# A change to a kernel

A Trainium2 kernel in raw Bass for eight cores. Each change is traced through the code before it is run; then its result is given, and at the end why.

## The inputs

From the reference program:

~~~python
D_MODEL = 2048
BATCH = 1
SEQ = 256
DEPTH = 1
CHUNK = 64
N_META = 16
MIX_DIM = D_MODEL
MLA_HEADS = 8
D_NOPE = 128
D_ROPE = 64
D_QK = D_NOPE + D_ROPE
D_V = 128
Q_RANK = 384
KV_RANK = 512
ROPE_THETA = 10000.0
ATTN_DIM = MLA_HEADS * D_V
Q_BLOCK = 128
CONV_DIM = MIX_DIM - ATTN_DIM
CONV_WIDTH = 3
IN_DIM = Q_RANK + KV_RANK + D_ROPE + 3 * CONV_DIM
PEER_HEADS = 8
N_KEYS = 128
N_EXPERTS = N_KEYS * N_KEYS
D_KEY = 256
D_HALF = D_KEY // 2
PEER_TOPK = 16
PEER_BLOCK = 128
DEEPNORM_ALPHA = (2.0 * DEPTH) ** 0.25
DEEPNORM_BETA = (8.0 * DEPTH) ** -0.25
EPS = 1e-5
NEG_INF = -1e30
kernel_name = "hybrid_mla_shortconv_peer_deepnorm"
_drawn_inputs = setup_inputs
def setup_inputs(seed: int = 0) -> dict:
    key = jax.random.key(seed)
    ks = jax.random.split(key, 24)
    f32 = jnp.float32
    def nrm(k, shape, scale):
        return jax.random.normal(k, shape, f32) * scale
    def gain(k, shape):
        return 1.0 + 0.02 * jax.random.normal(k, shape, f32)
    return {
        "x": nrm(ks[0], (BATCH, SEQ, D_MODEL), 1.0),
        "meta_tokens": nrm(ks[1], (N_META, D_MODEL), 1.0),
        "ln0_g": gain(ks[2], (D_MODEL,)),
        "ln0_b": nrm(ks[3], (D_MODEL,), 0.02),
        "w_in": nrm(ks[4], (DEPTH, D_MODEL, IN_DIM), D_MODEL ** -0.5),
        "q_norm_g": gain(ks[5], (DEPTH, Q_RANK)),
        "kv_norm_g": gain(ks[6], (DEPTH, KV_RANK)),
        "w_uq": nrm(ks[7], (DEPTH, Q_RANK, MLA_HEADS * D_QK), Q_RANK ** -0.5),
        "w_ukv": nrm(ks[8], (DEPTH, KV_RANK, MLA_HEADS * (D_NOPE + D_V)), KV_RANK ** -0.5),
        "conv_w": nrm(ks[9], (DEPTH, CONV_WIDTH, CONV_DIM), CONV_WIDTH ** -0.5),
        "attn_out_g": gain(ks[10], (DEPTH, ATTN_DIM)),
        "conv_out_g": gain(ks[11], (DEPTH, CONV_DIM)),
        "w_o": nrm(ks[12], (DEPTH, MIX_DIM, D_MODEL), MIX_DIM ** -0.5 * DEEPNORM_BETA),
        "ln1_g": gain(ks[13], (DEPTH, D_MODEL)),
        "ln1_b": nrm(ks[14], (DEPTH, D_MODEL), 0.02),
        "peer_w_query": nrm(ks[15], (DEPTH, D_MODEL, PEER_HEADS * D_KEY), D_MODEL ** -0.5),
        "peer_sub_keys": nrm(ks[16], (DEPTH, 2, N_KEYS, D_HALF), D_HALF ** -0.5),
        "peer_u": nrm(ks[17], (DEPTH, N_EXPERTS, D_MODEL), D_MODEL ** -0.5),
        "peer_v": nrm(ks[18], (DEPTH, N_EXPERTS, D_MODEL), DEEPNORM_BETA),
        "ln2_g": gain(ks[19], (DEPTH, D_MODEL)),
        "ln2_b": nrm(ks[20], (DEPTH, D_MODEL), 0.02),
    }
def setup_inputs(seed=0):
    import zlib
    import numpy as np
    out = dict(_drawn_inputs(seed))
    spreads = {}
    factors = {}
    for name, (base, spread) in spreads.items():
        noise = np.random.default_rng([zlib.crc32(name.encode()), seed]).standard_normal(out[name].shape)
        drawn = base * np.exp(spread * noise) if base else spread * noise
        out[name] = __import__('jax').numpy.asarray(drawn.astype(out[name].dtype))
    for name, factor in factors.items():
        out[name] = (out[name] * factor).astype(out[name].dtype)
    return out
~~~

## The kernel

This version passes the check below. Parts that the changes do not touch are left out, as marked.

~~~python
from contextlib import ExitStack
import numpy as np
import concourse.bass as bass
from concourse import mybir
ALU = mybir.AluOpType
ACT = mybir.ActivationFunctionType
AX = mybir.AxisListType
F32 = mybir.dt.float32
U32 = mybir.dt.uint32
P = 128
CORES = 8
D = 2048
KT = D // P
SEQ, META = 256, 16
L = META + SEQ
T = SEQ // CORES
J = P // T
W = D // J
PREV = 2
HEADS, D_NOPE, D_ROPE, D_V = 8, 128, 64, 128
HALF = D_ROPE // 2
D_QK = D_NOPE + D_ROPE
Q_RANK, KV_RANK = 384, 512
QT, KVT = Q_RANK // P, KV_RANK // P
HPG = HEADS // J
CONV_DIM = 1024
CT = CONV_DIM // P
CONV_W = 3
CHUNK = 64
OFF_KR = Q_RANK + KV_RANK
OFF_B = OFF_KR + D_ROPE
OFF_C = OFF_B + CONV_DIM
OFF_H = OFF_C + CONV_DIM
PEER_HEADS, N_KEYS, D_HALF, TOPK = 8, 128, 128, 16
BATCHES = PEER_HEADS // J
TILES = BATCHES * TOPK
ALPHA = 2.0 ** 0.25
EPS = 1e-5
SCALE = float(D_QK) ** -0.5
NEG = -2.0 ** 100
THETA = 10000.0
KEY_TILES = [(0, P), (P, P), (2 * P, META)]
KV_W = KV_RANK + D_ROPE + Q_RANK
RING = 15
BN = 6
class Columns:
    def __init__(self, *fields):
        self.at, self.width = {}, 0
        for name, n in fields:
            self.at[name] = (self.width, n)
            self.width += n
    def cut(self, array, name, parts=P):
        lo, n = self.at[name]
        return array[0:parts, lo:lo + n]
EARLY = Columns(("ident", P), ("same_token", P), ("block_mask", J), ("ln0_gT", KT), ("ln0_bT", KT),
                ("conv_w", CT * CONV_W), ("conv_g", CT))
ROWS = Columns(("ln0_g", W), ("ln0_b", W), ("kv_g", KV_RANK), ("q_g", Q_RANK), ("attn_g", HPG * D_V), ("mask", L),
               ("ln1_g", W), ("ln1_b", W), ("ln2_g", W), ("ln2_b", W))
MIDDLE = Columns(("key_cos", 3 * HALF), ("key_sin", 3 * HALF), ("q_cos", HALF), ("q_sin", HALF),
                 ("iota", TOPK), ("sub_keys", 2 * N_KEYS))
SPREADS = [(lo, min(512, ROWS.width - lo)) for lo in range(0, ROWS.width, 512)]
ROW_PARTS = J * len(SPREADS)
def order_of_tokens(core):
    own = META + core * T
    first = list(range(own - PREV, own + T))
    return first + [p for p in list(range(META, L)) + list(range(META)) if p not in first]
# ... lines 67 to 70 left out
    def tables(positions):
        ang = positions.astype(np.float32)[:, None] * inv[None, :]
        return np.cos(ang), np.sin(ang)
# ... lines 74 to 82 left out
        "mask": np.broadcast_to(mask, (J, L)), "key_cos": key_cos.reshape(P, -1), "key_sin": key_sin.reshape(P, -1),
        "q_cos": q_cos, "q_sin": q_sin, "iota": np.broadcast_to(np.arange(TOPK), (P, TOPK)),
    }
X_ORDER = (2, 0, 1)
STREAM = ([("x", t) for t in X_ORDER]
          + [item for i in range(KT // 2) for item in (("ch", 2 * i), ("ch", 2 * i + 1), ("kvq", i))]
          + [("uq", k) for k in range(QT)] + [("b", k) for k in range(KT // 2)] + [("uk", k) for k in range(2)]
          + [("uv", k) for k in range(2)] + [("wo", k) for k in range(KT)] + [("pq", k) for k in range(KT)])
N_LOADS = len(STREAM)
STREAM += [(kind, g) for g in range(TILES) for kind in ("u", "v")]
PLACE = {item: n for n, item in enumerate(STREAM)}
def build(nc, x_all, early_in, rows_in, middle_in, weights, peer_u, peer_v, out):
    ctx = ExitStack()
    def sb(name, shape, dt=F32):
        return ctx.enter_context(nc.sbuf_tensor(name, shape, dt))
    def sem(name):
        return ctx.enter_context(nc.semaphore(name))
    with ctx:
        ring = sb("ring", [P, RING, D])
        early, middle = sb("early", [P, EARLY.width]), sb("middle", [P, MIDDLE.width])
        rows_sb = sb("rows_sb", [P, ROWS.width])
        hT = sb("hT", [P, KT * L])
        own_h = sb("own_h", [P, W])
        stats, own_stats = sb("stats", [P, 3, J * BN]), sb("own_stats", [P, BN])
        spread_stats = sb("spread_stats", [P, J, BN])
        mv = sb("mv", [P, 4, 2])
        std, rstd = sb("std", [P, 4]), sb("rstd", [P, 1])
        ln0_scale = sb("ln0_scale", [P, 3, 2])
        ones, eps = sb("ones", [P, P]), sb("eps", [P, 1])
        y, tap = sb("y", [P, CT, T]), sb("tap", [P, CT, T])
        square = sb("square", [P, KV_RANK])
        mean_sq = sb("mean_sq", [P, 8])
        rms = sb("rms", [P, 8])
        ckv = sb("ckv", [P, 3, KV_RANK])
# ... lines 117 to 124 left out
        pT, pTm = sb("pT", [P, 2 * HPG * P]), sb("pTm", [META, HPG * P])
        on, mixA = sb("on", [P, HPG, D_V]), sb("mixA", [P, HPG, P])
        bsb, oc, mixC = sb("bsb", [P, CONV_DIM // J]), sb("oc", [P, CT, T]), sb("mixC", [P, CT, T])
        conv_rms = sb("conv_rms", [P, T])
        tv, ti = sb("tv", [P, 2, TOPK]), sb("ti", [P, 2, TOPK], U32)
        tif = sb("tif", [P, 2, TOPK])
        best, bi = sb("best", [P, TOPK]), sb("bi", [P, TOPK], U32)
        bhl, bhlf = sb("bhl", [P, 2, TOPK], U32), sb("bhlf", [P, 2, TOPK])
        key = sb("key", [P, 2, TOPK])
        row_f, rows = sb("row_f", [P, TOPK]), sb("rows", [P, TILES], U32)
        gate, gsum = sb("gate", [P, TOPK]), sb("gsum", [P, 4])
        dot, acted = sb("dot", [P, TILES]), sb("acted", [P, TILES])
        def reuse(buffer, *shapes):
            lo = 0
            for shape in shapes:
                n, names = int(np.prod(shape)), "abc"[:len(shape)]
                yield buffer[:, lo:lo + n].rearrange(f"p ({' '.join(names)}) -> p {' '.join(names)}",
                                                     **dict(zip(names, shape)))
                lo += n
            assert lo <= buffer.shape[1]
        resid, h1, h1_alpha, spread, mixing, sc, sc2, pqT, cand = reuse(
            hT, (W,), (W,), (W,), (J, P), (TILES, T), (2, N_KEYS), (2, N_KEYS), (2, P), (TOPK * TOPK,))
# ... lines 147 to 159 left out
        psum = ctx.enter_context(nc.psum_tensor("psum", [P, 8 * 512], F32))
        ps = [psum[:, b * 512:(b + 1) * 512] for b in range(8)]
        h1_rows = psum[:, 4 * 512:8 * 512]
        ident, same_token = EARLY.cut(early, "ident"), EARLY.cut(early, "same_token")
        landed = [sem(f"landed{s}") for s in range(RING)]
        gathered = [sem(f"gathered{s}") for s in range(RING)]
        early_loaded, rows_loaded, middle_loaded = sem("early_loaded"), sem("rows_loaded"), sem("middle_loaded")
        blocks_made, rows_spread, rows_copied = sem("blocks_made"), sem("rows_spread"), sem("rows_copied")
        used = {kind: sem(f"{kind}_used") for kind in ("ch", "kvq", "uq", "b", "uk", "uv", "wo", "pq", "u", "v")}
        vec_step = sem("vec_step")
        eps_set, var_ready, rooted = sem("eps_set"), sem("var_ready"), sem("rooted")
        ln0_scaled, x_normed_act, x_normed_dve = sem("ln0_scaled"), sem("x_normed_act"), sem("x_normed_dve")
        own_picked, own_ready = sem("own_picked"), sem("own_ready")
        stats_spread, stats_folded = sem("stats_spread"), sem("stats_folded")
# ... lines 174 to 190 left out
                                                                 sem("oc_summed"), sem("mixC_ready"))
        spread_ready = sem("spread_ready")
        h1_ready, h1_turned, h1T_act, h1T_dve, h1_spread = (sem("h1_ready"), sem("h1_turned"), sem("h1T_act"),
                                                            sem("h1T_dve"), sem("h1_spread"))
        pq_copied, pq_turned, pqT_copied, keyed, sc_copied = (sem("pq_copied"), sem("pq_turned"), sem("pqT_copied"),
                                                              sem("keyed"), sem("sc_copied"))
        best_shifted, gate_exped, rows_ready, gated = (sem("best_shifted"), sem("gate_exped"), sem("rows_ready"),
                                                       sem("gated"))
        gelu_done, mixing_ready = sem("gelu_done"), sem("mixing_ready")
        out_ready, stored = sem("out_ready"), sem("stored")
        def slot(kind, k, width=D):
            return ring[:, PLACE[kind, k] % RING, 0:width]
        def wait_landed(eng, kind, k):
            n = PLACE[kind, k]
            if n < N_LOADS:
                eng.wait_ge(landed[n % RING], 16 * (n // RING + 1))
            else:
                loads = len(range(n % RING, N_LOADS, RING))
                eng.wait_ge(gathered[n % RING], 16 * (n // RING + 1 - loads))
        def wait_slot_free(eng, n):
            if n >= RING:
                kind, k = STREAM[n - RING]
                if kind == "x":
                    eng.wait_ge(hT_odd, KT // 2)
                else:
                    eng.wait_ge(used[kind], k + 1)
        spread_banks = (0, 1, 2, 4, 5, 6, 7, 0, 1)
        assert len(spread_banks) == len(SPREADS)
        def ch_part(k, which, g):
            return slot("ch", k).rearrange("p (w g n) -> p w g n", w=2, g=2)[:, which, g]
        def kvq_part(k, lo, n):
            return slot("kvq", k // 2, 2 * KV_W).rearrange("p (k n) -> p k n", k=2)[:, k % 2, lo:lo + n]
        block = ctx.enter_context(nc.Block())
        @block.sync
        def _(sp):
            for n in range(N_LOADS):
                kind, k = STREAM[n]
                wait_slot_free(sp, n)
                if kind == "x":
                    lo, rows_n = KEY_TILES[k]
                    sp.dma_start(ring[0:rows_n, n % RING, :], x_all[lo:lo + rows_n, :]).then_inc(landed[n % RING], 16)
                    if k == X_ORDER[-1]:
                        sp.dma_start(middle[:, :], middle_in[:, :]).then_inc(middle_loaded, 16)
                else:
                    src = weights[kind][k]
                    sp.dma_start(ring[:, n % RING, 0:src.shape[1]], src).then_inc(landed[n % RING], 16)
            sp.wait_ge(out_ready, 1)
            sp.dma_start(out[:, 0:W // 2], resid[:, 0:W // 2]).then_inc(stored, 16)
            sp.wait_ge(stored, 2 * 16)
        @block.gpsimd
        def _(pool):
            pool.wait_ge(early_loaded, 16)
            nc.gpsimd.tensor_copy(row_blocks[:, 0:ROW_PARTS * T].rearrange("p (c t) -> p c t", t=T),
                                  ident[0:ROW_PARTS, 0:ROW_PARTS].unsqueeze(2).to_broadcast([ROW_PARTS, ROW_PARTS, T])
                                  ).then_inc(blocks_made, 1)
            for g in range(TILES):
                if g % TOPK == 0:
                    pool.wait_ge(rows_ready, g // TOPK + 1)
                for kind, table in (("u", peer_u), ("v", peer_v)):
                    n = PLACE[kind, g]
                    wait_slot_free(pool, n)
                    pool.indirect_dma_start(ring[:, n % RING, :], None, table[:, :],
                                            bass.IndirectOffsetOnAxis(ap=rows[:, g:g + 1], axis=0)
                                            ).then_inc(gathered[n % RING], 16)
        @block.tensor
        def _(pe):
            mm = nc.tensor.matmul
            def rows_of(j, n=T):
                return slice(j * n, (j + 1) * n)
            def fold_stats(bank, count):
                pe.wait_ge(stats_spread, count)
                mm(ps[bank][:, 0:J * BN], same_token, spread_stats[:, :, :].rearrange("p j s -> p (j s)"),
                   start=True, stop=True).then_inc(stats_folded, 1)
            def spread_rows(n):
                lo, w = SPREADS[n]
                if spread_banks[n] in spread_banks[:n]:
                    pe.wait_ge(rows_copied, spread_banks.index(spread_banks[n]) + 1)
                mm(ps[spread_banks[n]][:, 0:w], row_blocks[:, n * P:(n + 1) * P], row_chunks[:, 0:w],
                   start=True, stop=True).then_inc(rows_spread, 1)
            pe.wait_ge(early_loaded, 16)
            pe.wait_ge(rows_loaded, 16)
            pe.wait_ge(blocks_made, 1)
# ... lines 273 to 281 left out
            for k in range(KT):
                if k >= 4:
                    pe.wait_ge(hT_even if k % 2 == 0 else hT_odd, (k - 4) // 2 + 1)
                for t, (lo, n) in enumerate(KEY_TILES):
                    last = nc.tensor.transpose(ps[4 + k % 4][:, lo:lo + n], slot("x", t)[0:n, k * P:(k + 1) * P],
                                               ident[0:n, 0:n])
                last.then_inc(h_turned, 1)
            def conv_inputs(k):
                pe.wait_ge(hT_even if k % 2 == 0 else hT_odd, k // 2 + 1)
                wait_landed(pe, "ch", k)
                for which in range(2):
                    for g in range(2):
                        last = mm(ps[which][rows_of(g, 64), :], hT[:, k, 0:64], ch_part(k, which, g),
                                  start=k == 0, stop=k == KT - 1)
                last.then_inc(used["ch"], 1)
            def latent(k):
                wait_landed(pe, "kvq", k // 2)
                for t in range(2):
                    mm(ps[4 + t][:, :], hT[:, k, t * P:(t + 1) * P], kvq_part(k, 0, KV_RANK),
                       start=k == 0, stop=k == KT - 1)
                    last = mm(ps[2][:, t * D_ROPE:(t + 1) * D_ROPE], hT[:, k, t * P:(t + 1) * P],
                              kvq_part(k, KV_RANK, D_ROPE), start=k == 0 and t == 0, stop=k == KT - 1 and t == 1)
                if k == KT - 1:
                    last.then_inc(kv_done, 1)
            def latent_quarters(i):
                first, final = i == 0, i == KT // J - 1
                for what, bank, at, lo, n, tokens in (
                        ("ckv", 6, 0, 0, KV_RANK, slice(L - T, L)),
                        ("q", 7, 0, KV_RANK + D_ROPE, Q_RANK, slice(PREV, PREV + T)),
                        ("kr", 7, Q_RANK, KV_RANK, D_ROPE, slice(L - T, L))):
                    for j in range(J):
                        k = J * i + j
                        last = mm(ps[bank][rows_of(j), at:at + n], hT[:, k, tokens], kvq_part(k, lo, n),
                                  start=first and what != "kr", stop=final and what != "q")
                        if what == "kr" and j % 2 == 1:
                            last.then_inc(used["kvq"], 1)
# ... lines 318 to 328 left out
            def gate_b(i):
                wait_landed(pe, "b", i)
                if i == 0:
                    pe.wait_ge(c_copied, 1)
                w = slot("b", i).rearrange("p (k j n) -> p k j n", k=2, j=J)
                for kk in range(2):
                    k = 2 * i + kk
                    for j in range(J):
                        last = mm(ps[0][rows_of(j), 0:CONV_DIM // J], hT[:, k, PREV:PREV + T], w[:, kk, j],
                                  start=k == 0, stop=k == KT - 1)
                last.then_inc(used["b"], 1)
# ... lines 340 to 437 left out
            def project(n):
                wait_landed(pe, "wo", n)
                for j in range(J):
                    if n < CT:
                        stat = mixC[:, n, :]
                    else:
                        h = n - CT
                        stat = mixA[:, h % HPG, (h // HPG) * T:(h // HPG + 1) * T]
                    last = mm(ps[1][rows_of(j), :], stat, slot("wo", n)[:, j * W:(j + 1) * W],
                              start=False, stop=n == KT - 1)
                last.then_inc(used["wo"], 1)
            pe.wait_ge(av_act, 1)
            pe.wait_ge(av_dve, 1)
            for i in range(HPG):
                for m in range(KVT):
# ... lines 453 to 459 left out
                    if i == HPG - 1 and m % 2 == 1:
                        last.then_inc(used["uv"], 1)
            mm(ps[1][:, :], ident, own_h[:, :], start=True, stop=False)
            pe.wait_ge(mixC_ready, 1)
            project(0)
            project(1)
            pe.wait_ge(o_squared, 1)
            mm(ps[3][:, 0:1], same_token, mean_sq[:, 4:5], start=True, stop=True).then_inc(o_summed, 1)
            project(2)
            project(3)
            pe.wait_ge(o_normed, 1)
            for i in range(HPG):
                last = nc.tensor.transpose(ps[3][:, P + i * P:P + (i + 1) * P], on[:, i, :], ident)
            last.then_inc(o_turned, 1)
            for n in range(4, CT):
                project(n)
            pe.wait_ge(mixA_ready, 1)
            for n in range(CT, KT):
                project(n)
            fold_stats(3, 1)
            pe.wait_ge(h1_ready, 1)
            for m in range(J):
                last = nc.tensor.transpose(ps[2 + m // 2][:, (m % 2) * P:(m % 2 + 1) * P], h1[:, m * P:(m + 1) * P],
                                           ident)
            last.then_inc(h1_turned, 1)
            def query(n):
                wait_landed(pe, "pq", n)
                batch, i = n // (KT // 2), n % (KT // 2)
                w = slot("pq", n).rearrange("p (k j n) -> p k j n", k=2, j=J)
                for kk in range(2):
                    k = 2 * i + kk
                    for j in range(J):
                        last = mm(ps[batch][rows_of(j), 0:2 * D_HALF], h1T[:, k % J, (k // J) * T:(k // J + 1) * T],
                                  w[:, kk, j], start=k == 0, stop=k == KT - 1)
                last.then_inc(used["pq"], 1)
            def turn_query(batch):
                pe.wait_ge(pq_copied, batch + 1)
                if batch:
                    pe.wait_ge(sc_copied, batch)
                for c in range(2):
                    last = nc.tensor.transpose(ps[3][:, c * P:(c + 1) * P], pq[:, c * D_HALF:(c + 1) * D_HALF], ident)
                last.then_inc(pq_turned, 1)
            def score_keys(batch):
                pe.wait_ge(pqT_copied, batch + 1)
                sub = MIDDLE.cut(middle, "sub_keys")
                for c in range(2):
                    last = mm(ps[3][:, (2 + c) * P:(3 + c) * P], pqT[:, c, :], sub[:, c * N_KEYS:(c + 1) * N_KEYS],
                              start=True, stop=True)
                last.then_inc(keyed, 1)
# ... lines 509 to 514 left out
            score_keys(0)
            pe.wait_ge(spread_ready, 1)
            for j in range(J):
                last = mm(ps[4 + j][:, :], spread[:, j, :], h1, start=True, stop=True)
            last.then_inc(h1_spread, 1)
            for n in range(KT // 2 + 1, KT):
                query(n)
            turn_query(1)
            score_keys(1)
            mm(ps[0][:, :], ident, h1_alpha, start=True, stop=False)
            for g in range(TILES):
                pe.wait_ge(mixing_ready, g + 1)
                wait_landed(pe, "v", g)
                for j in range(J):
                    last = mm(ps[0][rows_of(j), :], mixing[:, g, :], slot("v", g)[:, j * W:(j + 1) * W],
                              start=False, stop=g == TILES - 1)
                last.then_inc(used["v"], 1)
            fold_stats(3, 2)
        @block.scalar
        def _(act):
            act.dma_start(early[:, :], early_in[:, :]).then_inc(early_loaded, 16)
            act.dma_start(row_chunks[:, :], rows_in[:, :]).then_inc(rows_loaded, 16)
            def copy_rows(n):
                lo, w = SPREADS[n]
                act.wait_ge(rows_spread, n + 1)
                nc.scalar.copy(rows_sb[:, lo:lo + w], ps[spread_banks[n]][:, 0:w]).then_inc(rows_copied, 1)
            def root(o, mean_square, scale=1.0):
                nc.scalar.activation(o, mean_square, ACT.Sqrt, scale=scale, bias=eps[0:o.shape[0], :]
                                     ).then_inc(rooted, 1)
            def deviation(norm, col, parts=P):
                act.wait_ge(var_ready, norm)
                root(std[0:parts, col:col + 1], mv[0:parts, col, 1:2])
            act.wait_ge(eps_set, 1)
# ... lines 548 to 557 left out
            for k in range(0, KT, 2):
                act.wait_ge(h_turned, k + 1)
                nc.scalar.activation(hT[:, k, :], ps[4 + k % 4][:, 0:L], ACT.Identity, scale=g0[:, k:k + 1],
                                     bias=b0[:, k:k + 1]).then_inc(hT_even, 1)
            def mean_square(src, dim, col, done, parts=P):
                nc.scalar.activation(square[0:parts, 0:src.shape[-1]], src, ACT.Square, scale=float(dim) ** -0.5,
                                     accum_out=mean_sq[0:parts, col:col + 1]).then_inc(done, 1)
            act.wait_ge(used["kvq"], KT // 2)
            nc.scalar.copy(q_part, ps[7][:, 0:Q_RANK + D_ROPE]).then_inc(q_parted, 1)
            nc.scalar.copy(csb, ps[0][:, :]).then_inc(c_copied, 1)
# ... lines 568 to 610 left out
            def queries(batch):
                act.wait_ge(used["pq"], (batch + 1) * KT // 2)
                if batch:
                    act.wait_ge(pq_turned, batch)
                nc.scalar.copy(pq[:, :], ps[batch][:, 0:2 * D_HALF]).then_inc(pq_copied, 1)
                act.wait_ge(pq_turned, batch + 1)
                if batch:
                    act.wait_ge(keyed, batch)
                nc.scalar.copy(pqT, ps[3][:, 0:2 * P].rearrange("p (c n) -> p c n", c=2)
                               ).then_inc(pqT_copied, 1)
            def softmax_gate(batch):
                act.wait_ge(best_shifted, batch + 1)
                nc.scalar.activation(gate[:, :], best[:, :], ACT.Exp, bias=gsum[:, 0:1], scale=1.0,
                                     accum_out=gsum[:, 1:2]).then_inc(gate_exped, 1)
# ... lines 625 to 628 left out
            for g in range(TILES):
                act.wait_ge(used["u"], g + 1)
                nc.scalar.activation(acted[:, g:g + 1], dot[:, g:g + 1], ACT.Gelu).then_inc(gelu_done, 1)
                act.wait_ge(gelu_done, g + 1)
                if g % TOPK == 0:
                    act.wait_ge(gated, g // TOPK + 1)
                nc.scalar.activation(mixing[:, g, :], mixing[:, g, :], ACT.Copy, scale=acted[:, g:g + 1]
                                     ).then_inc(mixing_ready, 1)
            deviation(5, 3)
            act.wait_ge(out_ready, 2)
            act.dma_start(out[:, W // 2:], resid[:, W // 2:]).then_inc(stored, 16)
        @block.vector
        def _(dve):
            steps = [0]
            def step(ins):
                steps[0] += 1
                ins.then_inc(vec_step, 1)
            def settle():
                dve.wait_ge(vec_step, steps[0])
            def link(ins):
                step(ins)
                settle()
            roots = [0]
            def rooted_next():
                roots[0] += 1
                dve.wait_ge(rooted, roots[0])
            def block_stats(src):
                link(nc.vector.bn_stats(own_stats[:, :], src))
                mask = EARLY.cut(early, "block_mask")
                shape = [P, J, BN]
                nc.vector.tensor_tensor(spread_stats[:, :, :], own_stats[:, :].unsqueeze(1).to_broadcast(shape),
                                        mask.unsqueeze(2).to_broadcast(shape), ALU.mult).then_inc(stats_spread, 1)
            def block_norm(o, src, g, b, bank, count, done, pieces=1):
                dve.wait_ge(stats_folded, count)
                nc.vector.bn_aggr(mv[:, 3, :], ps[bank][:, 0:J * BN]).then_inc(var_ready, 1)
                dve.wait_ge(var_ready, 3 + count)
                cuts = [slice(n * W // pieces, (n + 1) * W // pieces) for n in range(pieces)]
                step(nc.vector.scalar_tensor_tensor(out=resid, in0=src, scalar=mv[:, 3, 0:1], in1=g,
                                                    op0=ALU.subtract, op1=ALU.mult))
                rooted_next()
                link(nc.vector.reciprocal(rstd[:, :], std[:, 3:4]))
                for cut in cuts:
                    nc.vector.scalar_tensor_tensor(out=o[:, cut], in0=resid[:, cut], scalar=rstd[:, 0:1], in1=b[:, cut],
                                                   op0=ALU.mult, op1=ALU.add).then_inc(done, 1)
            def row_stats(t):
                n = KEY_TILES[t][1]
                wait_landed(dve, "x", t)
                for c in range(J):
                    step(nc.vector.bn_stats(stats[0:n, t, c * BN:(c + 1) * BN],
                                            slot("x", t)[0:n, c * 512:(c + 1) * 512]))
                settle()
                nc.vector.bn_aggr(mv[0:n, t, :], stats[0:n, t, :]).then_inc(var_ready, 1)
            def row_scale(t):
                n = KEY_TILES[t][1]
                rooted_next()
                link(nc.vector.reciprocal(ln0_scale[0:n, t, 0:1], std[0:n, t:t + 1]))
                if t == 0:
                    nc.vector.tensor_scalar(ln0_scale[:, t, 1:2], mv[:, t, 0:1], ln0_scale[:, t, 0:1], -1.0,
                                            ALU.mult, ALU.mult).then_inc(ln0_scaled, 1)
                else:
                    nc.vector.tensor_scalar(slot("x", t)[0:n], slot("x", t)[0:n], mv[0:n, t, 0:1],
                                            ln0_scale[0:n, t, 0:1], ALU.subtract, ALU.mult).then_inc(x_normed_dve, 1)
            nc.vector.memset(eps[:, :], EPS).then_inc(eps_set, 1)
            nc.vector.memset(ones[:, :], 1.0)
# ... lines 693 to 700 left out
            for k in range(1, KT, 2):
                dve.wait_ge(h_turned, k + 1)
                nc.vector.tensor_scalar(hT[:, k, :], ps[4 + k % 4][:, 0:L], g0[:, k:k + 1], b0[:, k:k + 1],
                                        ALU.mult, ALU.add).then_inc(hT_odd, 1)
            dve.wait_ge(own_picked, 1)
            dve.wait_ge(rows_copied, len(SPREADS))
# ... lines 707 to 725 left out
            def rotate(o, other, src, cos, sin, done):
                lo, hi = slice(0, HALF), slice(HALF, D_ROPE)
                for half, other_half in ((lo, hi), (hi, lo)):
                    step(nc.vector.tensor_tensor(o[..., half], src[..., half], cos, ALU.mult))
                    step(nc.vector.tensor_tensor(other[..., half], src[..., other_half], sin, ALU.mult))
                settle()
                nc.vector.tensor_tensor(o[..., lo], o[..., lo], other[..., lo], ALU.subtract).then_inc(done, 1)
                nc.vector.tensor_tensor(o[..., hi], o[..., hi], other[..., hi], ALU.add).then_inc(done, 1)
            def rotate_keys(t, raw):
                n = KEY_TILES[t][1]
                if t:
                    dve.wait_ge(krot_ready, 2 * t)
                cos, sin = (MIDDLE.cut(middle, name, n)[:, t * HALF:(t + 1) * HALF] for name in ("key_cos", "key_sin"))
                rotate(krot[0:n, t, :], rope_a[0:n, :], raw, cos, sin, krot_ready)
            def rms_norm(o, src, col, gain, done, parts=P):
                rooted_next()
                link(nc.vector.reciprocal(rms[0:parts, col:col + 1], rms[0:parts, col:col + 1]))
                nc.vector.scalar_tensor_tensor(out=o, in0=src, scalar=rms[0:parts, col:col + 1], in1=gain,
                                               op0=ALU.mult, op1=ALU.mult).then_inc(done, 1)
# ... lines 745 to 771 left out
            nc.vector.tensor_copy(qrT[:, :, :], ps[5][0:D_ROPE, 0:HPG * P].rearrange("p (i n) -> p i n", i=HPG)
                                  ).then_inc(qrT_ready, 1)
            dve.wait_ge(used["uk"], 2)
            nc.vector.tensor_copy(qp[:, 1, :], ps[7][:, :]).then_inc(qp_dve, 1)
            dve.wait_ge(qp_turned, 2)
            nc.vector.tensor_copy(qpT[:, :, P:], ps[7][:, :].rearrange("p (m n) -> p m n", m=KVT)).then_inc(qpT_dve, 1)
            for i in range(HPG):
                dve.wait_ge(scored, i + 1)
                link(nc.vector.tensor_tensor(prob[:, i, :], ps[2 + i][:, 0:L], ROWS.cut(rows_sb, "mask"), ALU.add))
                link(nc.vector.tensor_reduce(smx[:, i, 0:1], prob[:, i, :], AX.X, ALU.max))
                nc.vector.tensor_scalar(smx[:, i, 1:2], smx[:, i, 0:1], -SCALE, None, ALU.mult).then_inc(shifted, 1)
            for i in range(HPG):
                dve.wait_ge(exped, i + 1)
# ... lines 785 to 789 left out
            link(nc.vector.tensor_tensor(oc[:, :, :].rearrange("p (j i) t -> p j i t", i=2), bT,
                                         y[:, :, :].rearrange("p (j i) t -> p j i t", i=2), ALU.mult))
            nc.vector.tensor_tensor(tap[:, :, :], oc[:, :, :], oc[:, :, :], ALU.mult).then_inc(oc_squared, 1)
            dve.wait_ge(p_turned, 1)
            nc.vector.tensor_copy(pTm[:, :], ps[5][0:META, 0:HPG * P]).then_inc(pTm_copied, 1)
# ... lines 795 to 804 left out
            link(nc.vector.reciprocal(rms[:, 4:5], rms[:, 4:5]))
            attn_g = ROWS.cut(rows_sb, "attn_g").rearrange("p (i n) -> p i n", i=HPG)
            nc.vector.scalar_tensor_tensor(out=on[:, :, :], in0=ps[2][:, 0:HPG * D_V].rearrange("p (i n) -> p i n", i=HPG),
                                           scalar=rms[:, 4:5], in1=attn_g, op0=ALU.mult, op1=ALU.mult
                                           ).then_inc(o_normed, 1)
            dve.wait_ge(o_turned, 1)
            nc.vector.tensor_copy(mixA[:, :, :], ps[3][:, P:P + HPG * P].rearrange("p (i n) -> p i n", i=HPG)
                                  ).then_inc(mixA_ready, 1)
            dve.wait_ge(used["wo"], KT)
            block_stats(ps[1][:, :])
            block_norm(h1, ps[1][:, :], ROWS.cut(rows_sb, "ln1_g"), ROWS.cut(rows_sb, "ln1_b"), 3, 1, h1_ready)
            dve.wait_ge(h1_ready, 1)
            nc.vector.tensor_tensor(spread, same_token.unsqueeze(1).to_broadcast([P, J, P]),
                                    EARLY.cut(early, "block_mask").unsqueeze(2).to_broadcast([P, J, P]), ALU.mult)
            nc.vector.tensor_scalar(h1_alpha, h1, ALPHA, None, ALU.mult).then_inc(spread_ready, 1)
            dve.wait_ge(h1_turned, 1)
            nc.vector.tensor_copy(h1T[:, 2:4, :], ps[3][:, 0:2 * P].rearrange("p (m n) -> p m n", m=2)
                                  ).then_inc(h1T_dve, 1)
            def top16(values, indices, src, spare):
                link(nc.vector.max(values[:, 0:8], src))
                step(nc.vector.max_index(indices[:, 0:8], values[:, 0:8], src))
                link(nc.vector.match_replace(spare, values[:, 0:8], src, -3.0e38))
                link(nc.vector.max(values[:, 8:16], spare))
                step(nc.vector.max_index(indices[:, 8:16], values[:, 8:16], spare))
            def pick(batch):
                dve.wait_ge(keyed, batch + 1)
                nc.vector.tensor_copy(sc, ps[3][:, 2 * P:4 * P].rearrange("p (c n) -> p c n", c=2)
                                      ).then_inc(sc_copied, 1)
                dve.wait_ge(sc_copied, batch + 1)
                for c in range(2):
                    top16(tv[:, c, :], ti[:, c, :], sc[:, c, :], sc2[:, c, :])
# ... lines 836 to 841 left out
                if batch:
                    dve.wait_ge(gated, batch)
                top16(best[:, :], bi[:, :], cand, cand2)
                settle()
                nc.vector.tensor_scalar(gsum[:, 0:1], best[:, 0:1], -1.0, None, ALU.mult).then_inc(best_shifted, 1)
                step(nc.vector.tensor_scalar(bhl[:, 0, :], bi[:, :], 4, None, ALU.logical_shift_right))
                link(nc.vector.tensor_scalar(bhl[:, 1, :], bi[:, :], TOPK - 1, None, ALU.bitwise_and))
# ... lines 849 to 852 left out
                                             bhlf[:, :, :].rearrange("p c k -> p (c k)").unsqueeze(2).to_broadcast(pairs),
                                             ALU.is_equal))
                for c in range(2):
                    step(nc.vector.tensor_tensor(hot[:, c], hot[:, c], tif[:, c, :].unsqueeze(1).to_broadcast(grid),
                                                 ALU.mult))
                settle()
                link(nc.vector.tensor_reduce(key[:, :, :], hot[:, :, :, :], AX.X, ALU.add))
                link(nc.vector.scalar_tensor_tensor(out=row_f[:, :], in0=key[:, 0, :], scalar=float(N_KEYS),
                                                    in1=key[:, 1, :], op0=ALU.mult, op1=ALU.add))
                nc.vector.tensor_copy(rows[:, batch * TOPK:(batch + 1) * TOPK], row_f[:, :]).then_inc(rows_ready, 1)
                dve.wait_ge(gate_exped, batch + 1)
                link(nc.vector.reciprocal(gsum[:, 2:3], gsum[:, 1:2]))
                link(nc.vector.tensor_scalar(gate[:, :], gate[:, :], gsum[:, 2:3], None, ALU.mult))
                shape = [P, TOPK, T]
                nc.vector.tensor_tensor(mixing[:, batch * TOPK:(batch + 1) * TOPK, :],
                                        same_token[:, 0:T].unsqueeze(1).to_broadcast(shape),
                                        gate[:, :].unsqueeze(2).to_broadcast(shape), ALU.mult).then_inc(gated, 1)
            pick(0)
            pick(1)
            dve.wait_ge(h1_spread, 1)
            for g in range(TILES):
                wait_landed(dve, "u", g)
                nc.vector.scalar_tensor_tensor(out=slot("u", g), in0=slot("u", g), scalar=1.0, in1=h1_rows,
                                               op0=ALU.mult, op1=ALU.mult, accum_out=dot[:, g:g + 1]
                                               ).then_inc(used["u"], 1)
            dve.wait_ge(used["v"], TILES)
            block_stats(ps[0][:, :])
            block_norm(resid, ps[0][:, :], ROWS.cut(rows_sb, "ln2_g"), ROWS.cut(rows_sb, "ln2_b"), 3, 2, out_ready,
                       pieces=2)
def kernel(**inputs):
    import concourse.bacc as bacc
    from concourse.bass_utils import run_bass_kernel_spmd
    a = {name: np.asarray(v) for name, v in inputs.items()}
    w_in, w_uq, w_ukv, w_o, w_pq = (a[n][0] for n in ("w_in", "w_uq", "w_ukv", "w_o", "peer_w_query"))
    def joined(table, names, parts):
        return np.ascontiguousarray(np.concatenate([np.asarray(table[n], np.float32).reshape(parts, -1)
                                                    for n in names], axis=1))
    def everywhere(v):
        return np.broadcast_to(v, (J, v.size))
    def row_chunks(rows):
        padded = np.zeros((J, len(SPREADS), 512), np.float32)
        for c, (lo, w) in enumerate(SPREADS):
            padded[:, c, 0:w] = rows[:, lo:lo + w]
        return np.ascontiguousarray(padded.transpose(1, 0, 2).reshape(ROW_PARTS, 512))
    def k_pairs(w):
        return w.reshape(KT // 2, 2, P, -1).transpose(0, 2, 1, 3).reshape(KT // 2, P, -1)
    kv_cols = np.concatenate([w_in[:, Q_RANK:OFF_KR], w_in[:, OFF_KR:OFF_B], w_in[:, 0:Q_RANK]], axis=1)
    heads = w_ukv.reshape(KV_RANK, HEADS, D_NOPE + D_V)
    uk = heads[:, :, :D_NOPE].transpose(2, 1, 0).reshape(P, 2, -1).transpose(1, 0, 2)
    uv = heads[:, :, D_NOPE:].reshape(2, 2, P, HEADS * D_V).transpose(0, 2, 1, 3).reshape(2, P, -1)
    weights = {
        "ch": w_in[:, OFF_C:].reshape(KT, P, -1), "kvq": k_pairs(kv_cols), "uq": w_uq.reshape(QT, P, -1),
        "b": k_pairs(w_in[:, OFF_B:OFF_C]), "uk": uk, "uv": uv,
        "wo": np.concatenate([w_o[HEADS * D_V:], w_o[:HEADS * D_V]]).reshape(KT, P, -1),
        "pq": np.concatenate([k_pairs(w_pq[:, b * D // 2:(b + 1) * D // 2]) for b in range(BATCHES)]),
    }
    params = {
        "ln0_gT": a["ln0_g"].reshape(KT, P).T, "ln0_bT": a["ln0_b"].reshape(KT, P).T,
        "conv_w": a["conv_w"][0].reshape(CONV_W * CT, P).T, "conv_g": a["conv_out_g"][0].reshape(CT, P).T,
        "kv_g": everywhere(a["kv_norm_g"][0]), "q_g": everywhere(a["q_norm_g"][0]), "attn_g": a["attn_out_g"][0],
        "sub_keys": a["peer_sub_keys"][0].transpose(2, 0, 1), "ln0_g": a["ln0_g"], "ln0_b": a["ln0_b"],
        "ln1_g": a["ln1_g"][0], "ln1_b": a["ln1_b"][0], "ln2_g": a["ln2_g"][0], "ln2_b": a["ln2_b"][0],
    }
    shared = {f"w_{n}": np.ascontiguousarray(w) for n, w in weights.items()}
    shared.update(peer_u=np.ascontiguousarray(a["peer_u"][0]), peer_v=np.ascontiguousarray(a["peer_v"][0]))
    positions = np.concatenate([a["meta_tokens"], a["x"][0]], axis=0)
    maps = []
    for core in range(CORES):
        known = {**constants(core), **params}
        maps.append({
            "x_all": np.ascontiguousarray(positions[order_of_tokens(core)]),
            "early": joined(known, EARLY.at, P), "middle": joined(known, MIDDLE.at, P),
            "rows": row_chunks(joined(known, ROWS.at, J)),
            **shared,
        })
    nc = bacc.Bacc("TRN2", target_bir_lowering=False, num_devices=CORES)
    ap = {n: nc.dram_tensor(f"in_{n}", v.shape, F32, kind="ExternalInput").ap() for n, v in maps[0].items()}
    out = nc.dram_tensor("out", (P, W), F32, kind="ExternalOutput").ap()
    build(nc, ap["x_all"], ap["early"], ap["rows"], ap["middle"],
          {n: ap[f"w_{n}"] for n in weights}, ap["peer_u"], ap["peer_v"], out)
    maps = [{f"in_{n}": v for n, v in m.items()} for m in maps]
    results = run_bass_kernel_spmd(nc, maps, core_ids=list(range(CORES))).results
    parts = [np.asarray(r["out"]).reshape(J, T, W).transpose(1, 0, 2).reshape(T, D) for r in results]
    return np.concatenate(parts, axis=0)[None]
~~~

## The check

Each version is built for the chip and then run in the instruction-level simulator with its race detector on. The run must end, and the outputs must be finite and agree with the reference within bounds. A version can fail by a data race, a semaphore race, a deadlock, NaN or inf, wrong values, a read of memory that it has not written, or a refusal by the build. The simulator fills memory that was never written with NaN and refuses most reads of bytes that still belong to an earlier tile.

## Change 1, to the kernel above

~~~diff
--- before.py
+++ after.py
@@ -43,6 +43,7 @@
 KV_W = KV_RANK + D_ROPE + Q_RANK
 RING = 15
 BN = 6
+HALF_W = W // 2
 class Columns:
     def __init__(self, *fields):
         self.at, self.width = {}, 0
@@ -89,7 +90,7 @@
           + [("uq", k) for k in range(QT)] + [("b", k) for k in range(KT // 2)] + [("uk", k) for k in range(2)]
           + [("uv", k) for k in range(2)] + [("wo", k) for k in range(KT)] + [("pq", k) for k in range(KT)])
 N_LOADS = len(STREAM)
-STREAM += [(kind, g) for g in range(TILES) for kind in ("u", "v")]
+STREAM += [("u", g) for g in range(TILES)] + [("v", g) for g in range(TILES)]
 PLACE = {item: n for n, item in enumerate(STREAM)}
 def build(nc, x_all, early_in, rows_in, middle_in, weights, peer_u, peer_v, out):
     ctx = ExitStack()
@@ -103,8 +104,8 @@
         rows_sb = sb("rows_sb", [P, ROWS.width])
         hT = sb("hT", [P, KT * L])
         own_h = sb("own_h", [P, W])
-        stats, own_stats = sb("stats", [P, 3, J * BN]), sb("own_stats", [P, BN])
-        spread_stats = sb("spread_stats", [P, J, BN])
+        stats, own_stats = sb("stats", [P, 3, J * BN]), sb("own_stats", [P, 2 * BN])
+        spread_stats = sb("spread_stats", [P, J * 2 * BN])
         mv = sb("mv", [P, 4, 2])
         std, rstd = sb("std", [P, 4]), sb("rstd", [P, 1])
         ln0_scale = sb("ln0_scale", [P, 3, 2])
@@ -131,7 +132,7 @@
         best, bi = sb("best", [P, TOPK]), sb("bi", [P, TOPK], U32)
         bhl, bhlf = sb("bhl", [P, 2, TOPK], U32), sb("bhlf", [P, 2, TOPK])
         key = sb("key", [P, 2, TOPK])
-        row_f, rows = sb("row_f", [P, TOPK]), sb("rows", [P, TILES], U32)
+        row_f, rows, last_rows = sb("row_f", [P, TOPK]), sb("rows", [P, TILES], U32), sb("last_rows", [P, 2], U32)
         gate, gsum = sb("gate", [P, TOPK]), sb("gsum", [P, 4])
         dot, acted = sb("dot", [P, TILES]), sb("acted", [P, TILES])
         def reuse(buffer, *shapes):
@@ -197,6 +198,7 @@
         best_shifted, gate_exped, rows_ready, gated = (sem("best_shifted"), sem("gate_exped"), sem("rows_ready"),
                                                        sem("gated"))
         gelu_done, mixing_ready = sem("gelu_done"), sem("mixing_ready")
+        first_half_landed, first_half_done = sem("first_half_landed"), sem("first_half_done")
         out_ready, stored = sem("out_ready"), sem("stored")
         def slot(kind, k, width=D):
             return ring[:, PLACE[kind, k] % RING, 0:width]
@@ -243,24 +245,30 @@
             nc.gpsimd.tensor_copy(row_blocks[:, 0:ROW_PARTS * T].rearrange("p (c t) -> p c t", t=T),
                                   ident[0:ROW_PARTS, 0:ROW_PARTS].unsqueeze(2).to_broadcast([ROW_PARTS, ROW_PARTS, T])
                                   ).then_inc(blocks_made, 1)
-            for g in range(TILES):
-                if g % TOPK == 0:
+            half_rows = peer_v.rearrange("e (h n) -> (e h) n", h=2)
+            for kind, g in STREAM[N_LOADS:]:
+                if kind == "u" and g % TOPK == 0:
                     pool.wait_ge(rows_ready, g // TOPK + 1)
-                for kind, table in (("u", peer_u), ("v", peer_v)):
-                    n = PLACE[kind, g]
-                    wait_slot_free(pool, n)
+                n, table = PLACE[kind, g], peer_u if kind == "u" else peer_v
+                wait_slot_free(pool, n)
+                if (kind, g) != ("v", TILES - 1):
                     pool.indirect_dma_start(ring[:, n % RING, :], None, table[:, :],
                                             bass.IndirectOffsetOnAxis(ap=rows[:, g:g + 1], axis=0)
                                             ).then_inc(gathered[n % RING], 16)
+                else:
+                    for h in range(2):
+                        pool.indirect_dma_start(ring[:, n % RING, h * D // 2:(h + 1) * D // 2], None, half_rows,
+                                                bass.IndirectOffsetOnAxis(ap=last_rows[:, h:h + 1], axis=0)
+                                                ).then_inc(gathered[n % RING] if h else first_half_landed, 16)
         @block.tensor
         def _(pe):
             mm = nc.tensor.matmul
             def rows_of(j, n=T):
                 return slice(j * n, (j + 1) * n)
-            def fold_stats(bank, count):
+            def fold_stats(bank, count, width):
                 pe.wait_ge(stats_spread, count)
-                mm(ps[bank][:, 0:J * BN], same_token, spread_stats[:, :, :].rearrange("p j s -> p (j s)"),
-                   start=True, stop=True).then_inc(stats_folded, 1)
+                mm(ps[bank][:, 0:width], same_token, spread_stats[:, 0:width], start=True, stop=True
+                   ).then_inc(stats_folded, 1)
             def spread_rows(n):
                 lo, w = SPREADS[n]
                 if spread_banks[n] in spread_banks[:n]:
@@ -476,7 +484,7 @@
             pe.wait_ge(mixA_ready, 1)
             for n in range(CT, KT):
                 project(n)
-            fold_stats(3, 1)
+            fold_stats(3, 1, J * BN)
             pe.wait_ge(h1_ready, 1)
             for m in range(J):
                 last = nc.tensor.transpose(ps[2 + m // 2][:, (m % 2) * P:(m % 2 + 1) * P], h1[:, m * P:(m + 1) * P],
@@ -521,15 +529,29 @@
                 query(n)
             turn_query(1)
             score_keys(1)
-            mm(ps[0][:, :], ident, h1_alpha, start=True, stop=False)
-            for g in range(TILES):
+            for h in range(2):
+                mm(ps[h][:, 0:HALF_W], ident, h1_alpha[:, h * HALF_W:(h + 1) * HALF_W], start=True, stop=False)
+            def v_part(g):
+                return slot("v", g).rearrange("p (h j n) -> p j h n", h=2, j=J)
+            for g in range(TILES - 1):
                 pe.wait_ge(mixing_ready, g + 1)
                 wait_landed(pe, "v", g)
-                for j in range(J):
-                    last = mm(ps[0][rows_of(j), :], mixing[:, g, :], slot("v", g)[:, j * W:(j + 1) * W],
-                              start=False, stop=g == TILES - 1)
+                for h in range(2):
+                    for j in range(J):
+                        last = mm(ps[h][rows_of(j), 0:HALF_W], mixing[:, g, :], v_part(g)[:, j, h],
+                                  start=False, stop=False)
                 last.then_inc(used["v"], 1)
-            fold_stats(3, 2)
+            g = TILES - 1
+            pe.wait_ge(mixing_ready, g + 1)
+            pe.wait_ge(first_half_landed, 16)
+            for j in range(J):
+                last = mm(ps[0][rows_of(j), 0:HALF_W], mixing[:, g, :], v_part(g)[:, j, 0], start=False, stop=True)
+            last.then_inc(first_half_done, 1)
+            wait_landed(pe, "v", g)
+            for j in range(J):
+                last = mm(ps[1][rows_of(j), 0:HALF_W], mixing[:, g, :], v_part(g)[:, j, 1], start=False, stop=True)
+            last.then_inc(used["v"], 1)
+            fold_stats(3, 2, J * 2 * BN)
         @block.scalar
         def _(act):
             act.dma_start(early[:, :], early_in[:, :]).then_inc(early_loaded, 16)
@@ -652,18 +674,21 @@
             def rooted_next():
                 roots[0] += 1
                 dve.wait_ge(rooted, roots[0])
-            def block_stats(src):
-                link(nc.vector.bn_stats(own_stats[:, :], src))
+            def spread_own(width):
                 mask = EARLY.cut(early, "block_mask")
-                shape = [P, J, BN]
-                nc.vector.tensor_tensor(spread_stats[:, :, :], own_stats[:, :].unsqueeze(1).to_broadcast(shape),
+                shape = [P, J, width]
+                nc.vector.tensor_tensor(spread_stats[:, 0:J * width].rearrange("p (j s) -> p j s", j=J),
+                                        own_stats[:, 0:width].unsqueeze(1).to_broadcast(shape),
                                         mask.unsqueeze(2).to_broadcast(shape), ALU.mult).then_inc(stats_spread, 1)
-            def block_norm(o, src, g, b, bank, count, done, pieces=1):
+            def block_norm(o, src, g, b, bank, count, done, width, pieces=1):
                 dve.wait_ge(stats_folded, count)
-                nc.vector.bn_aggr(mv[:, 3, :], ps[bank][:, 0:J * BN]).then_inc(var_ready, 1)
+                nc.vector.bn_aggr(mv[:, 3, :], ps[bank][:, 0:J * width]).then_inc(var_ready, 1)
                 dve.wait_ge(var_ready, 3 + count)
                 cuts = [slice(n * W // pieces, (n + 1) * W // pieces) for n in range(pieces)]
-                step(nc.vector.scalar_tensor_tensor(out=resid, in0=src, scalar=mv[:, 3, 0:1], in1=g,
+                centred, gain = resid, g
+                if pieces > 1:
+                    centred, gain = (a.rearrange("p (h n) -> p h n", h=pieces) for a in (resid, g))
+                step(nc.vector.scalar_tensor_tensor(out=centred, in0=src, scalar=mv[:, 3, 0:1], in1=gain,
                                                     op0=ALU.subtract, op1=ALU.mult))
                 rooted_next()
                 link(nc.vector.reciprocal(rstd[:, :], std[:, 3:4]))
@@ -811,8 +836,9 @@
             nc.vector.tensor_copy(mixA[:, :, :], ps[3][:, P:P + HPG * P].rearrange("p (i n) -> p i n", i=HPG)
                                   ).then_inc(mixA_ready, 1)
             dve.wait_ge(used["wo"], KT)
-            block_stats(ps[1][:, :])
-            block_norm(h1, ps[1][:, :], ROWS.cut(rows_sb, "ln1_g"), ROWS.cut(rows_sb, "ln1_b"), 3, 1, h1_ready)
+            link(nc.vector.bn_stats(own_stats[:, 0:BN], ps[1][:, :]))
+            spread_own(BN)
+            block_norm(h1, ps[1][:, :], ROWS.cut(rows_sb, "ln1_g"), ROWS.cut(rows_sb, "ln1_b"), 3, 1, h1_ready, BN)
             dve.wait_ge(h1_ready, 1)
             nc.vector.tensor_tensor(spread, same_token.unsqueeze(1).to_broadcast([P, J, P]),
                                     EARLY.cut(early, "block_mask").unsqueeze(2).to_broadcast([P, J, P]), ALU.mult)
@@ -859,6 +885,11 @@
                 link(nc.vector.tensor_reduce(key[:, :, :], hot[:, :, :, :], AX.X, ALU.add))
                 link(nc.vector.scalar_tensor_tensor(out=row_f[:, :], in0=key[:, 0, :], scalar=float(N_KEYS),
                                                     in1=key[:, 1, :], op0=ALU.mult, op1=ALU.add))
+                if batch == BATCHES - 1:
+                    for h in range(2):
+                        step(nc.vector.tensor_scalar(last_rows[:, h:h + 1], row_f[:, TOPK - 1:TOPK], 2.0, float(h),
+                                                     ALU.mult, ALU.add))
+                    settle()
                 nc.vector.tensor_copy(rows[:, batch * TOPK:(batch + 1) * TOPK], row_f[:, :]).then_inc(rows_ready, 1)
                 dve.wait_ge(gate_exped, batch + 1)
                 link(nc.vector.reciprocal(gsum[:, 2:3], gsum[:, 1:2]))
@@ -875,10 +906,13 @@
                 nc.vector.scalar_tensor_tensor(out=slot("u", g), in0=slot("u", g), scalar=1.0, in1=h1_rows,
                                                op0=ALU.mult, op1=ALU.mult, accum_out=dot[:, g:g + 1]
                                                ).then_inc(used["u"], 1)
+            dve.wait_ge(first_half_done, 1)
+            step(nc.vector.bn_stats(own_stats[:, 0:BN], ps[0][:, 0:HALF_W]))
             dve.wait_ge(used["v"], TILES)
-            block_stats(ps[0][:, :])
-            block_norm(resid, ps[0][:, :], ROWS.cut(rows_sb, "ln2_g"), ROWS.cut(rows_sb, "ln2_b"), 3, 2, out_ready,
-                       pieces=2)
+            link(nc.vector.bn_stats(own_stats[:, BN:2 * BN], ps[1][:, 0:HALF_W]))
+            spread_own(2 * BN)
+            block_norm(resid, psum[:, 0:2 * 512].rearrange("p (h n) -> p h n", h=2)[:, :, 0:HALF_W],
+                       ROWS.cut(rows_sb, "ln2_g"), ROWS.cut(rows_sb, "ln2_b"), 3, 2, out_ready, 2 * BN, pieces=2)
 def kernel(**inputs):
     import concourse.bacc as bacc
     from concourse.bass_utils import run_bass_kernel_spmd
@@ -914,7 +948,8 @@
         "ln1_g": a["ln1_g"][0], "ln1_b": a["ln1_b"][0], "ln2_g": a["ln2_g"][0], "ln2_b": a["ln2_b"][0],
     }
     shared = {f"w_{n}": np.ascontiguousarray(w) for n, w in weights.items()}
-    shared.update(peer_u=np.ascontiguousarray(a["peer_u"][0]), peer_v=np.ascontiguousarray(a["peer_v"][0]))
+    halves_first = a["peer_v"][0].reshape(-1, J, 2, HALF_W).transpose(0, 2, 1, 3).reshape(-1, D)
+    shared.update(peer_u=np.ascontiguousarray(a["peer_u"][0]), peer_v=np.ascontiguousarray(halves_first))
     positions = np.concatenate([a["meta_tokens"], a["x"][0]], axis=0)
     maps = []
     for core in range(CORES):
~~~

### Trace

1. Hunks in order.
   - `HALF_W` = 256 is new.
   - The gather part of `STREAM` becomes u0..u31, then v0..v31.
   - `own_stats` grows to [P, 12] and `spread_stats` becomes flat [P, 48].
   - `last_rows` [P, 2] U32 and the semaphores `first_half_landed` and `first_half_done` are new.
   - The pool loop walks `STREAM[N_LOADS:]`; v31 becomes two half gathers from `half_rows`.
   - `fold_stats` takes a width.
   - The final accumulation goes to columns 0:256 of banks 0 and 1.
   - `block_stats` becomes `spread_own`; `block_norm` takes a width and, with pieces, views operands as [P, 2, 256].
   - `pick` writes `last_rows` in batch 1.
   - The tail computes stats per half.
   - The host permutes `peer_v` columns.

2. Stream arithmetic. Loads are 3 + 24 + 3 + 8 + 2 + 2 + 16 + 16 = 74 = `N_LOADS`. So u0 is n = 74 (slot 14), u31 is 105, v0 is 106 and v31 is 137 (slot 2).

3. Can the new order deadlock? u0 waits `rows_ready` 1 and the slot of n = 59, which is pq1. u14 waits pq15. u15 (n = 89) waits `used["u"]` 1; u16 waits `rows_ready` 2. The vector engine runs `pick(0)`, `pick(1)`, waits `h1_spread`, then consumes u slots, with no wait on any v in that loop. `h1_spread` comes from the tensor engine before the final v loop. v0 waits u17 used (count 18), and v14 (n = 120) waits u31. v15 waits `used["v"]` 1, given after `mixing_ready` 1 and v0 landed; `mixing_ready` needs `used["u"]`, `gelu_done` and `gated`, none of which needs v. Each wait points backwards, so no cycle appears in the printed lines.

4. Do gather counts still match? For v31, loads in slot 2 are n = 2, 17, 32, 47, 62, five of them. The wait is 16 * (9 + 1 - 5) = 80. Gathers on slot 2 are 77, 92, 107, 122, 137, with 137 contributing 16 only through h = 1. That totals 80. The h = 0 half has its own semaphore, waited at 16. The Trainium skill (DMA page) warns that two in-flight DMAs sharing one semaphore can satisfy a count early; here the two halves use different semaphores, and an earlier gather on slot 2 was consumed before `wait_slot_free` let the next one go. For v31 that is `used["v"]` 17, v16 being n = 122. Both halves follow this wait on the pool's queue.

5. Is `last_rows` written in time, and correctly? `row_f` is settled by its `link`. Two `step` writes compute 2 * row + h, then `settle()` waits for both before the copy that raises `rows_ready` to 2. The pool passed `rows_ready` 2 at u16, long before v31. Column TOPK - 1 = 15 of batch 1 is `rows` column 31, the row for v31. Values stay at or below 32767, exact in fp32. `half_rows` is [32768, 1024] with contiguous rows, so index 2e + h is half h of expert e, landing at slot columns h * 1024.

6. Does the layout agree? The host puts columns in (h, j, n) order: 2 * 4 * 256. `v_part` splits a slot as `(h j n)` and yields `p j h n`, so `[:, j, h]` is 256 contiguous fp32, original columns j * 512 + h * 256 + n. It goes to partitions of block j, bank h. `h1_alpha[:, h * 256:...]` seeds the same bank. Half 0 of v31 occupies exactly slot columns 0:1024, which is all the first-half matmuls read. Values agree.

7. Bank 1 is a new accumulator here; who used it last? `query` batch 1 wrote `ps[1]`, and the scalar engine copied it with `pq_copied`. `turn_query(1)` waits `pq_copied` 2 before the new seed matmul. The earlier vector reads for `h1` are behind `h1_ready`. Bank 0's batch 0 copy is behind `pq_copied` 1. Each seed is one `start=True` over all four quadrants of its own bank, so no zero region clears the other bank; later matmuls carry `start=False`. The Trainium skill's PSUM page limits that clearing to one bank, which makes the two open groups safe.

8. Does the vector read of bank 0 meet a tensor write? `first_half_done` rides on the j = 3 matmul into bank 0. The TensorE page says matmuls complete in program order, so the other three are finished as well. After it the tensor engine writes only bank 1, then bank 3. The bank 1 `bn_stats` waits `used["v"]` 32; increments are 31 in the loop plus one at the end. `fold_stats` waits `stats_spread` 2, after the statistics reads.

9. Statistics hazards. The first `own_stats` half is a `step`, the second a `link`; the latter's `settle` covers both before `spread_own(2 * BN)` reads 12 columns. Its old reader, the first spread, finished before `stats_folded` 1, which the vector engine waited on. The same wait frees `spread_stats` from the first fold. For the second use the fold reads 48 columns, all written as 4 * 12; the first uses 24. Bank 3 is free: `sc_copied` for `pick(1)` is on the vector queue before the tail, and the fold follows `stats_spread` 2. `bn_aggr` gets eight six-value groups of 256 columns each, summing to the 2048-wide row.

10. Is the normalising operand legal? `psum[:, 0:1024]` viewed as (2, 512) and cut to 256 is [P, 2, 256] with a step of one bank within the same partition; it is the sole PSUM tensor input. `resid` and the gain are viewed the same way, so shapes match, and h * 256 + n is the correct output column. A read across banks is supported, and `h1_rows` already spans four. The result pieces then use flat 256-wide cuts, and `out_ready` still gets two increments. `var_ready` stays 5.

11. Left-out lines: parts of `constants`, the convolution and `pick` are not printed, so other uses of `own_stats`, `spread_stats` or old helper signatures cannot be checked there; no printed line suggests one. SBUF growth is about 128 bytes.

12. Weighing. No ordering hole, count mismatch or layout slip turned up. The riskiest new access is the early vector read of bank 0 beside the last matmuls; `dve.wait_ge(first_half_done, 1)` closes it, with those matmuls going to bank 1. The indirect gather through a rearranged table leaves slight doubt over how the builder scales its offset. The forecast is a pass.

Verdict before the run: it passes the check (chance of passing: 88 in 100).

### Result

The version passed the check. It also gave the right result on a Trainium2 chip.

## Why change 1 passed

A near version failed with a data race:

~~~text
PsumBankConflict: PSUM bank conflict (core 0): PE WRITE(psum) and the earlier DVE READ(psum) both use PSUM bank 0, partitions 0-31, and nothing orders them: the earlier instruction is DVE instruction #205 and engine PE is only synchronized with DVE instructions through #204.
Prior Instruction I-2078 : DVE BNStats wait:S[first_half_done]>=1 out=[dt.float32@own_stats_set:[[12, 128], [1, 6]]] in=[dt.float32@psum_set:[[4096, 128], [1, 256]]]  update:S[vec_step]++1
[cut]
~~~

From that version to this one (the hunks that bear on the fault; one other is left out):

~~~diff
--- before.py
+++ after.py
@@ -530,6 +530,6 @@
             turn_query(1)
             score_keys(1)
-            mm(ps[0][:, :], ident, h1_alpha, start=True, stop=False)
-            halves = ps[0].rearrange("p (h n) -> p h n", h=2)
+            for h in range(2):
+                mm(ps[h][:, 0:HALF_W], ident, h1_alpha[:, h * HALF_W:(h + 1) * HALF_W], start=True, stop=False)
             def v_part(g):
                 return slot("v", g).rearrange("p (h j n) -> p j h n", h=2, j=J)
@@ -537,6 +537,8 @@
                 pe.wait_ge(mixing_ready, g + 1)
                 wait_landed(pe, "v", g)
-                for j in range(J):
-                    last = mm(halves[rows_of(j)], mixing[:, g, :], v_part(g)[:, j], start=False, stop=False)
+                for h in range(2):
+                    for j in range(J):
+                        last = mm(ps[h][rows_of(j), 0:HALF_W], mixing[:, g, :], v_part(g)[:, j, h],
+                                  start=False, stop=False)
                 last.then_inc(used["v"], 1)
             g = TILES - 1
@@ -548,5 +550,5 @@
             wait_landed(pe, "v", g)
             for j in range(J):
-                last = mm(ps[0][rows_of(j), HALF_W:W], mixing[:, g, :], v_part(g)[:, j, 1], start=False, stop=True)
+                last = mm(ps[1][rows_of(j), 0:HALF_W], mixing[:, g, :], v_part(g)[:, j, 1], start=False, stop=True)
             last.then_inc(used["v"], 1)
             fold_stats(3, 2, J * 2 * BN)
@@ -905,8 +910,8 @@
             step(nc.vector.bn_stats(own_stats[:, 0:BN], ps[0][:, 0:HALF_W]))
             dve.wait_ge(used["v"], TILES)
-            link(nc.vector.bn_stats(own_stats[:, BN:2 * BN], ps[0][:, HALF_W:W]))
+            link(nc.vector.bn_stats(own_stats[:, BN:2 * BN], ps[1][:, 0:HALF_W]))
             spread_own(2 * BN)
-            block_norm(resid, ps[0][:, :], ROWS.cut(rows_sb, "ln2_g"), ROWS.cut(rows_sb, "ln2_b"), 3, 2, out_ready,
-                       2 * BN, pieces=2)
+            block_norm(resid, psum[:, 0:2 * 512].rearrange("p (h n) -> p h n", h=2)[:, :, 0:HALF_W],
+                       ROWS.cut(rows_sb, "ln2_g"), ROWS.cut(rows_sb, "ln2_b"), 3, 2, out_ready, 2 * BN, pieces=2)
 def kernel(**inputs):
     import concourse.bacc as bacc
~~~

The easiest place to break was the early statistics read, `nc.vector.bn_stats(own_stats[:, 0:BN], ps[0][:, 0:HALF_W])`, issued after `first_half_done` while the v31 second-half matmuls may still run. The PSUM page states the rule: two engines may not access one bank and quadrant at the same time, even at disjoint columns.

The near version kept both halves in bank 0. Its last matmuls wrote `ps[0][rows_of(j), HALF_W:W]` with only v31's landing as a new wait, so nothing ordered them after the read. Its message says this: a PE write and the earlier DVE `BNStats` read, which waited `first_half_done`>=1, both on bank 0, partitions 0-31. The message does not print the PE instruction; it is likely the j = 0 second-half matmul.

In this version that matmul writes `ps[1][rows_of(j), 0:HALF_W]`, so the read has bank 0 to itself. The read of bank 1 waits `used["v"]` at `TILES` = 32, reached by 31 loop increments plus the last one. The next PE write after that, `fold_stats(3, 2, J * 2 * BN)`, goes to bank 3 and waits for `stats_spread`. Seeding each bank with its own `start=True` matmul keeps both accumulation groups intact.

The trace in hindsight. The forecast was right. Step 8 decided it: once `first_half_done` is raised, the tensor engine writes only bank 1, then bank 3; step 7 cleared bank 1's earlier users in the printed lines.

Step 9 holds in "eight six-value groups of 256 columns each, summing to the 2048-wide row". `J * 2 * BN` = 48 values do make eight groups of six, and 8 * 256 = 2048, so the numbers hold. These counts hold as well: 74 loads, v31 at n = 137, wait 80, `last_rows` up to 32767.

The doubt in step 12 over the offset into `half_rows` is settled by the pass in the simulator and the right result on the chip. Step 11 rested on left-out lines and named none as deciding.

To carry over. When a PSUM read is moved ahead of remaining matmuls and nothing orders them after it, check that those matmuls write another bank, or at least another quadrant: unordered accesses to disjoint columns of one bank still conflict.
